# A change to a kernel

A Trainium2 kernel in raw Bass. Each change is traced through the code before it is run; then its result is given, and at the end why.

## The inputs

From the reference program:

~~~python
D_MODEL = 2048
BATCH = 1
SEQ = 256
DEPTH = 1
HEAD_DIM = 128
NSA_HEADS = 8
NSA_KV_HEADS = 2
NSA_GROUP = NSA_HEADS // NSA_KV_HEADS
CMP_BLOCK = 32
CMP_STRIDE = 16
SEL_BLOCK = 64
N_SEL = 16
WINDOW = 512
SEL_QUERY_BLOCK = 64
FORCE_BONUS = 1e4
DSA_HEADS = 8
KV_LATENT = 256
IDX_HEADS = 4
IDX_DIM = 64
DSA_TOPK_MAX = 256
QUERY_BLOCK = 128
GMLP_GROUPS = 8
GMLP_GROUP_DIM = 128
GMLP_WIDTH = GMLP_GROUPS * GMLP_GROUP_DIM
GMLP_CHUNK = 128
N_BRANCHES = 3
BRANCH_WIDTH = D_MODEL // 2
KV_COLS = NSA_KV_HEADS * HEAD_DIM
IN_SPLITS = (NSA_HEADS * HEAD_DIM,
             KV_COLS, KV_COLS,
             KV_COLS, KV_COLS,
             KV_COLS, KV_COLS,
             NSA_HEADS * 3,
             DSA_HEADS * HEAD_DIM,
             KV_LATENT,
             IDX_HEADS * IDX_DIM,
             IDX_DIM,
             IDX_HEADS,
             2 * GMLP_WIDTH,
             N_BRANCHES * D_MODEL)
IN_COLS = sum(IN_SPLITS)
N_GROUPS = 4
EXPERTS_PER_GROUP = 4
~~~

The reference program's inputs, by name, type and shape:

~~~text
x: float32 [1, 256, 2048]
w_in: float32 [1, 2048, 12380]
cmp_w1: float32 [1, 2, 4096, 128]
cmp_w2: float32 [1, 2, 128, 128]
cmp_pe: float32 [1, 2, 32, 128]
w_uk: float32 [1, 8, 256, 128]
w_uv: float32 [1, 8, 256, 128]
kv_norm_g: float32 [1, 256]
gmlp_ln_g: float32 [1, 1024]
gmlp_ln_b: float32 [1, 1024]
gmlp_w_s: float32 [1, 8, 128, 128]
gmlp_b_s: float32 [1, 8, 128]
w_branch: float32 [1, 3, 1024, 2048]
w_out: float32 [1, 2048, 2048]
ln1_g: float32 [1, 2048]
ln1_b: float32 [1, 2048]
router_group_w: float32 [1, 2048, 4]
router_group_b: float32 [1, 4]
router_expert_w: float32 [1, 2048, 16]
router_expert_b: float32 [1, 16]
expert_w_gate: float32 [1, 16, 2048, 512]
expert_w_up: float32 [1, 16, 2048, 512]
expert_w_down: float32 [1, 16, 512, 2048]
ln2_g: float32 [1, 2048]
ln2_b: float32 [1, 2048]
~~~

## The kernel

This version passes the check below. Parts that the changes do not touch are left out, as marked.

~~~python
from contextlib import ExitStack, contextmanager
import numpy as np
import concourse.bass as bass
from concourse import mybir
F32, F32R, I32 = mybir.dt.float32, mybir.dt.float32r, mybir.dt.int32
ALU, ACT, AX = mybir.AluOpType, mybir.ActivationFunctionType, mybir.AxisListType
P = 128
D = 2048
S = 256
T = S // P
KT = D // P
HEADS, KV, HD = 8, 2, 128
GROUP = HEADS // KV
CMP, STRIDE = 32, 16
NC = (S - CMP) // STRIDE + 1
# ... lines 16 to 23 left out
DE = 512
SLOTS = 64
# ... lines 26 to 28 left out
MRAW = 16
MU = 24
# ... lines 31 to 36 left out
C_QB, C_CKV, C_QI, C_KI, C_UV, C_GM = 2584, 3608, 3864, 4120, 4188, 6236
LB = 4
CW, CG = 16, 32
# ... lines 40 to 44 left out
QUADS = KT // 4
# ... lines 46 to 61 left out
def build(nc, A, out):
# ... lines 63 to 66 left out
    def sb(name, shape, dt=F32):
        size = -(-int(np.prod(shape[1:])) * 4 // 32) * 32
        off = offset[0]
        offset[0] += size
        assert offset[0] <= 229344, (name, offset[0])
        made[name] = off
        return at(name, off, shape, dt)
    with ExitStack() as ctx:
        def sem(name):
            return ctx.enter_context(nc.semaphore(name))
        w_in = A["w_in"][0]
        units = []
        def chunk_units(c0):
            for q in range(QUADS):
                src = w_in[q * 512:(q + 1) * 512, c0:c0 + 512].rearrange("(k p) n -> p k n", p=P)
                units.append((src, 4, 512))
        chunks = {}
        def chunk(name, c0):
            chunks[name] = (len(chunks), len(units))
            chunk_units(c0)
# ... lines 87 to 93 left out
        for j in range(2):
            for q in range(2):
                src = A["cmp_w1"][0, j, q * 2048:(q + 1) * 2048, :].rearrange("(l p) m -> p l m", p=P)
                units.append((src, 16, P))
# ... lines 98 to 115 left out
        raw = sb("raw", [P, RAW, UNIT])
        whi = sb("whi", [P, SPLIT, UNIT], F32R)
        wlo = sb("wlo", [P, SPLIT, UNIT], F32R)
        xhi = sb("xhi", [P, KT, S], F32R)
        xlo = sb("xlo", [P, KT, S], F32R)
        acc = sb("acc", [P, T, D])
        o1 = sb("o1", [P, 2, HEADS, S], F32R)
        o2 = sb("o2", [P, 2, HEADS, S], F32R)
        qall = sb("qaT", [P, 2 * HEADS, S])
        made["qbT"] = made["qaT"] + HEADS * S * 4
        qaT, qbT = qall[:, 0:HEADS, :], qall[:, HEADS:, :]
        ksT, kwx = sb("ksT", [P, KV, S]), sb("kwx", [P, KV, CW + S])
        vs, vw = sb("vs", [P, T, KV * HD]), sb("vw", [P, T, KV * HD])
        cT = sb("cT", [P, LAT // P, S])
        ident = sb("ident", [P, P])
        dist = sb("dist", [P, 3 * P])
        ddsa = sb("ddsa", [P, 3 * P])
        distc = sb("distc", [P, T, NC + 1])
        slopes = sb("slopes", [P, HEADS])
        rowok = sb("rowok", [P, 1])
        gall = sb("gall", [P, GROUP, 12])
        sm = sb("sm", [P, T, NSM])
        qst = sb("qst", [P, 2, S])
        sP = sb("sP", [P, 4, 3 * P])
        sC = sb("sC", [P, 2, T, CG])
        pT = sb("pT", [P, 4, 512])
        khT = sb("khT", [P, 2, S])
        vh = sb("vh", [P, 2, T, HD])
        wuk = sb("wuk", [P, 2, 2, HD])
        wuv = sb("wuv", [P, 2, 2, HD])
# ... lines 146 to 151 stand in the diff
        kcT, vcT = at("kcT", R, [P, KV, S]), at("vcT", R + 2048, [P, KV, S])
        XP = CMP * KV * NC
        xpk = at("xpk", R + 4096, [P, XP])
        xpkh = at("xpkh", R + 4096 + 4 * XP, [P, XP], F32R)
        xpkl = at("xpkl", R + 4096 + 8 * XP, [P, XP], F32R)
        xpv = at("xpv", O1, [P, XP])
        xpvh = at("xpvh", O1 + 4 * XP, [P, XP], F32R)
# ... lines 159 to 184 left out
        out_acc = at("out_acc", O2, [P, T, D])
# ... lines 186 to 190 left out
        yhi, ylo = at("yhi", made["qbT"], [P, 2, 512], F32R), at("ylo", made["qbT"] + 4096, [P, 2, 512], F32R)
# ... lines 192 to 197 left out
        mraw = [at(f"mraw{j}", o, [P, UNIT]) for j, o in enumerate(places)]
# ... lines 199 to 206 left out
        ysb = at("ysb", places[ring[(LAST0 + MU - MRAW) % MRAW]], [P, D])
# ... lines 208 to 212 left out
        hh, hT = carve(0, "hh", [P, DE]), carve(0, "hT", [P, DE // P, 2 * SLOTS])
        hot, cmb = carve(0, "hot", [P, T, 2 * SLOTS]), carve(0, "cmb", [P, T, 2 * SLOTS])
        bw = at("bw", made["ksT"], [P, KT, NG + NE])
        wsl, lgT = carve(0, "wsl", [P, S], F32R), carve(0, "lgT", [P, S])
        assert small[0] <= made["ksT"] + 8192
        before, ones = carve(1, "before", [P, P]), carve(1, "ones", [P, P])
# ... lines 219 to 235 left out
        main = [ctx.enter_context(nc.psum_tensor(f"main{j}", [P, 2, 512], F32)) for j in range(2)]
        att = ctx.enter_context(nc.psum_tensor("att", [P, 4, 512], F32))
# ... lines 238 to 268 left out
        silu_ok, h_ok, ht_ps, ht_out, y_ps, y_out, sc_ps, sc_free, y_hi, y_lo = sems("silu_ok h_ok ht_ps ht_out y_ps y_out sc_ps sc_free y_hi y_lo")
# ... lines 270 to 273 left out
        def expert_unit(r, pair, quarters=False):
            e = pair * 2 + r % 2
            if r < 4 * QUADS:
                q, name = r // 4, ("expert_w_gate", "expert_w_up")[r % 4 // 2]
                rows = A[name][0, bass.ds(e, 1), q * 512:(q + 1) * 512, :]
                return rows.rearrange("a (p k) f -> p a (k f)", p=P)
            if quarters:
                c = (r - 4 * QUADS) // 2
# ... lines 282 to 287 stand in the diff
                g = m * MU + r
                j = place(g)
                return j, mbase[j] + 16 * sum(1 for e in range(g + 1) if place(e) == j)
            base = LOOP0 if turns[0] == "loop" else LAST0
            j = ring[(base + r) % MRAW]
            static = sum(1 for e in range(FIRST * MU) if place(e) == j)
            turn = sum(1 for e in range(MU) if ring[(LOOP0 + e) % MRAW] == j)
# ... lines 295 to 312 left out
        def moe_loads(sp):
# ... lines 314 to 320 left out
                sp.wait_ge(pair_done, m + 1)
                for r in range(MU):
                    sp.wait_ge(m_used, m * MU + FIRST * MU + r - MRAW + 1)
                    load_unit(sp, r, (m + FIRST) % PAIRS, ring[(LOOP0 + r) % MRAW])
            for r in range(MU):
                sp.wait_ge(m_used, turns * MU + FIRST * MU + r - MRAW + 1)
                load_unit(sp, r, PAIRS - 1, ring[(LAST0 + r) % MRAW], quarters=True)
# ... lines 328 to 333 stand in the diff
        def moe_pe(pe, residual_T, route):
            bank = main[(NCH + 2) % 2][:, 0, :]
            lt = bank[:, 0:T * 32].rearrange("p (t n) -> p t n", t=T)[:, :, 0:NG + NE]
            pe.wait_ge(lt_out, 1)
            pe.wait_ge(out_free, 3)
            for t in range(T):
                pe.matmul(lt[:, t, :], lgT[:, t * P:(t + 1) * P], fold[:], start=(t == 0), stop=False,
                          skip_group_check=True)
# ... lines 342 to 348 left out
            for t in range(T):
                pe.wait_ge(t_out, 4 + t)
                for kk in range(4):
                    ins = pe.matmul(lt[:, t, :], xT[:, kk, t * P:(t + 1) * P], wr[:, 12 + kk, 0:NG + NE], start=False,
                                    stop=(kk == 3), skip_group_check=True)
# ... lines 354 to 357 left out
            r_ = main[1][:, 0, :]
            flat = sel[:].rearrange("p t e -> p (t e)")
            pe.matmul(r_[:, 0:T * NE], before[:], flat, start=True, stop=False, skip_group_check=True)
            pe.matmul(r_[:, NE:T * NE], ones[:], sel[:, 0, :], start=False, stop=True,
                      skip_group_check=True).then_inc(pos_ps, 1)
            pe.matmul(main[1][:, 1, 0:T * NE], ones[:], flat, start=True, stop=True).then_inc(r_ps, 1)
            keep_warm(pe, 3)
            pe.wait_ge(z_ok, T)
            def gather(q):
                for k in range(4 * q, 4 * q + 4):
                    for t in range(T):
                        ins = pe.matmul(att[:, q, k % 4 * P:(k % 4 + 1) * P], xr[:, t, k * P:(k + 1) * P], hot[:, t, :],
                                        start=(k % 4 == 0 and t == 0), stop=(t == 1), skip_group_check=True)
                ins.then_inc(xg_ps, 1)
            def scatter(c, before):
                pe.wait_ge(y_lo, before * 4 + c + 1)
                for t in range(T):
                    n = 2 * c + t
                    if n >= 2:
                        pe.wait_ge(sc_free, before * 8 + n)
# ... lines 378 to 390 stand in the diff
                def unit(r):
                    j, value = landed_value(r, fixed, turns)
                    return mraw[j], mlanded[j], value
                def gate_up(q):
                    pe.wait_ge(xg_out, 1 + q + m * 4)
                    for w in range(2):
                        for a in range(2):
                            _, landed_, value = unit(4 * q + 2 * w + a)
                            pe.wait_ge(landed_, value)
                        for kk in range(4):
                            k = 4 * q + kk
                            for a in range(2):
                                src = unit(4 * q + 2 * w + a)[0]
                                half = slice(a * SLOTS, (a + 1) * SLOTS)
                                ins = pe.matmul(main[0][half, w, :], xg[:, k, half], src[:, kk * DE:(kk + 1) * DE],
# ... lines 406 to 408 left out
                def put(c):
                    if fixed != 0:
                        scatter(c, m - 1)
# ... lines 412 to 423 left out
                pe.wait_ge(sc_free, 1 + m * 8)
                for t in range(T):
                    pe.transpose(main[1][:, 1, t * P:(t + 1) * P], hot[:, t, :], ident[:])
                for t in range(T):
                    ins = pe.matmul(main[1][:, 1, S:S + 2], cmb[:, t, :], ones[:, 0:2], start=(t == 0), stop=(t == 1),
                                    skip_group_check=True)
# ... lines 430 to 432 left out
                for j in range(2):
                    pe.wait_ge(h_ok, 1 + j + m * 2)
                    if j == 1:
                        pe.wait_ge(wsl_out, 1 + m)
                    for f in range(2):
                        ins = pe.transpose(main[1][:, j, f * P:(f + 1) * P], hh[:, (2 * j + f) * P:(2 * j + f + 1) * P],
                                           ident[:])
# ... lines 440 to 446 stand in the diff
                        for f in range(DE // P):
# ... lines 448 to 459 stand in the diff
                        pe.wait_ge(ht_out, 1 + f // 2 + m * 2)
                    for a in range(2):
                        _, landed_, value = unit(4 * QUADS + 2 * f + a)
                        pe.wait_ge(landed_, value)
                    for c in range(4):
                        for a in range(2):
                            src = unit(4 * QUADS + 2 * f + a)[0]
                            half = slice(a * SLOTS, (a + 1) * SLOTS)
                            ins = pe.matmul(att[half, c, :], hT[:, f, half], src[:, c * 512:(c + 1) * 512],
                                            start=(f == 0), stop=(f == DE // P - 1))
                            if c == 3:
                                ins.then_inc(m_used, 1)
                            elif f == DE // P - 1 and a == 1:
                                ins.then_inc(y_ps, 1)
# ... lines 474 to 480 left out
        def act_tail(act, copy_T):
            copy_T(2)
            act.wait_ge(lt_ps, 1)
            act.activation(lgT[:], att[:, 3, 0:S], ACT.Copy).then_inc(lt_out, 1)
            act.activation(warm[:, 0:1], rowok[:], ACT.Sqrt)
            for t in range(T):
                act.wait_ge(t_ps, 4 + t)
                act.activation(xT[:, :, t * P:(t + 1) * P], att[:, t, :].rearrange("p (k s) -> p k s", s=P),
                               ACT.Copy).then_inc(t_out, 1)
            act.wait_ge(l1_var, 1)
            act.activation(rstd[:], bag[:, :, 1], ACT.Sqrt).then_inc(l1_std, 1)
# ... lines 492 to 501 left out
            def pair_step(m, final):
# ... lines 503 to 509 left out
                act.activation(wsl[:], main[1][:, 1, 0:S], ACT.Copy)
                act.activation(wc[:], main[1][:, 1, S:S + 2], ACT.Copy).then_inc(wsl_out, 1)
                act.wait_ge(m_used, 4 * QUADS + m * MU)
                for j in range(2):
                    cols = slice(j * 256, (j + 1) * 256)
                    act.activation(hh[:, cols], main[0][:, 0, cols], ACT.Silu).then_inc(silu_ok, 1)
                for j in range(2):
# ... lines 517 to 533 stand in the diff
                pair_step(m, False)
                if m == 0:
                    signal_pair()
            act.wait_ge(np_ok, 1)
            turns = act.value_load(runs[0:1, 0:1], min_val=1, max_val=1 + PAIRS * (PASSES - 1))
            with act.Fori(0, turns) as m:
                pair_step(m + FIRST, False)
# ... lines 541 to 544 left out
            act.activation(rstd[:], bag[:, :, 1], ACT.Sqrt).then_inc(l2_std, 1)
        def dve_moe(dve, ch):
# ... lines 547 to 549 left out
            psl = main[(NCH + 2) % 2][:, 0, 0:64].rearrange("p (t n) -> p t n", t=T)[:, :, 0:NG + NE]
            for t in range(T):
                ins = dve.scalar_tensor_tensor(lg[:, t, :], psl[:, t, :], rstd[:, t:t + 1], ein[:, t, :], ALU.mult, ALU.add)
# ... lines 553 to 566 left out
            dve.tensor_tensor(eg[:], lg[:, :, 0:NG], top1[:, :, 0:1].to_broadcast([P, T, NG]), ALU.subtract).then_inc(eg_in, 1)
            link(dve.scalar_tensor_tensor(ein[:], oh1[:], NEG, lg[:], ALU.mult, ALU.add))
            first_max(oh2, ein, top2)
            ohb = oh1[:, :, 0:NG].unsqueeze(3).to_broadcast([P, T, NG, EG])
            dve.tensor_tensor(ed4[:], top2[:, :, 1:], top1[:, :, 1:], ALU.subtract)
            link(dve.tensor_tensor(ein[:], oh1[:], oh2[:], ALU.add))
# ... lines 573 to 577 left out
            dve.tensor_reduce(ed[:], ed4[:], AX.X, ALU.add).then_inc(ed_in, 1)
            dve.wait_ge(pos_ps, 1)
            r_ = main[1][:, 0, :]
            link(dve.tensor_copy(pos[:].rearrange("p t e -> p (t e)"), r_[:, 0:T * NE]))
            def slots(pair, n):
                for t in range(T):
                    for a in range(2):
                        e = bass.ds(pair * 2 + a, 1) if n is not None else slice(a, a + 1)
# ... lines 586 to 588 left out
            def slot_weights(pair, n):
                for t in range(T):
                    for a in range(2):
                        e = bass.ds(pair * 2 + a, 1) if n is not None else slice(a, a + 1)
# ... lines 593 to 596 left out
                pe_ = pos[:, :, bass.ds(pair * 2, 2) if n is not None else slice(0, 2)]
                dve.tensor_scalar(pe_, pe_, float(-SLOTS), None, ALU.add)
            slots(0, None)
            dve.wait_ge(r_ps, T + 1)
            dve.tensor_copy(tot[:].rearrange("p t e -> p (t e)"), main[1][:, 1, 0:T * NE]).then_inc(sc_free, 1)
            dve.wait_ge(sc_free, 1)
            link(dve.tensor_tensor(tot[:, 0, :], tot[:, 0, :], tot[:, 1, :], ALU.add))
# ... lines 604 to 607 left out
            link(dve.tensor_reduce(cnt[:, 0:1], cnt[:, 1:PASSES], AX.X, ALU.add))
            dve.tensor_scalar(runs[:, 0:1], cnt[:, 0:1], 1.0, None, ALU.add).then_inc(np_ok, 1)
            dve.wait_ge(eg_out, 1)
            link(dve.tensor_reduce(gp[:], eg[:], AX.X, ALU.add))
            link(dve.reciprocal(gp[:], gp[:]))
            dve.wait_ge(ed_out, 1)
            link(dve.tensor_scalar(wt1[:], ed[:], 1.0, None, ALU.add))
# ... lines 615 to 620 left out
            for t in range(T):
                ins = dve.scalar_tensor_tensor(ein[:, t, NG:], oh1[:, t, NG:], wt1[:, t:t + 1], oh2[:, t, NG:], ALU.mult, ALU.add)
# ... lines 623 to 628 left out
            def add(m, n, t, cols):
                dve.wait_ge(sc_ps, n + 1 + m * 8)
                dve.tensor_tensor(out_acc[:, t, cols], out_acc[:, t, cols], main[1][:, n % 2, :], ALU.add).then_inc(sc_free, 1)
            def gated(m):
                dve.wait_ge(wsl_out, 1 + m)
                for j in range(2):
                    cols = slice(j * 256, (j + 1) * 256)
# ... lines 636 to 659 stand in the diff
                dve.wait_ge(m_used, once[1] + 1)
                dve.wait_ge(l1_in, 32)
                dve.wait_ge(z_ok, T)
                for t in range(T):
                    for q in range(QUADS):
                        cols = slice(q * 512, (q + 1) * 512)
                        ins = dve.scalar_tensor_tensor(out_acc[:, t, cols].rearrange("p (m k) -> p m k", k=4),
                                                       xr[:, t, cols].rearrange("p (k m) -> p m k", k=4), ALPHA,
                                                       l1g[:, cols].rearrange("p (m k) -> p m k", k=4), ALU.mult, ALU.mult)
                link(ins)
                for t in range(T):
                    ins = dve.scalar_tensor_tensor(out_acc[:, t, :], l1b[:], ALPHA, out_acc[:, t, :], ALU.mult, ALU.add)
# ... lines 672 to 690 left out
            def second(n):
                t, cols = blocks[n]
                dve.wait_ge(centred, n + 1)
                dve.scalar_tensor_tensor(out_acc[:, t, cols], out_acc[:, t, cols], rstd[:, t:t + 1], l2b[:, cols], ALU.mult,
                                         ALU.add).then_inc(out_ok, 1)
            for n, (t, cols) in enumerate(blocks):
                dve.scalar_tensor_tensor(out_acc[:, t, cols], out_acc[:, t, cols], bag[:, t, 0:1], l2g[:, cols], ALU.subtract,
# ... lines 698 to 703 left out
            second(len(blocks) - 1)
        def dve_tail(dve, link, lo_at, merged):
            def residual(c):
# ... lines 707 to 710 left out
                cols = slice(c * 512, (c + 1) * 512)
                for t in range(T):
# ... lines 713 to 717 left out
                    ins = dve.scalar_tensor_tensor(xr[:, t, cols].rearrange("p (k m) -> p k m", k=4),
                                                   x_of(c)[:, t, :].rearrange("p (m k) -> p k m", k=4), ALPHA,
                                                   main[(NCH + c) % 2][:, t, :].rearrange("p (m k) -> p k m", k=4),
                                                   ALU.mult, ALU.add)
                    if c == 3:
                        ins.then_inc(out_free, 1)
                        dve.wait_ge(out_free, 4 + t)
                        ins = dve.bn_stats(bst[:, t, c, :], xr[:, t, cols])
# ... lines 726 to 729 left out
                for t in range(T):
                    ins = dve.bn_stats(bst[:, t, c, :], xr[:, t, cols])
                return ins
            for u in range(U1 + 2, U1 + 16):
# ... lines 734 to 738 left out
                if u == U1 + 12:
                    dve.wait_ge(gw_ok, 1)
                    dve.tensor_reduce(sums[:, 0, :], wr[:, :, 0:NG + NE].rearrange("p k n -> p n k"), AX.X, ALU.add)
                    dve.tensor_reduce(sums[:, 1, :], bw[:].rearrange("p k n -> p n k"), AX.X, ALU.add).then_inc(gs_ok, 1)
# ... lines 743 to 752 left out
            dve.tensor_scalar(bag[:, :, 1], bag[:, :, 1], EPS, None, ALU.add).then_inc(l1_var, 1)
            dve.wait_ge(l1_std, 1)
            link(dve.reciprocal(rstd[:], rstd[:]))
            dve.scalar_tensor_tensor(nmr[:], bag[:, :, 0], -1.0, rstd[:], ALU.mult, ALU.mult).then_inc(l1_mul, 1)
# ... lines 757 to 764 left out
        def _(sp):
            def load_x(q):
                cols = slice(q * 512, (q + 1) * 512)
                sp.dma_start(xin[:, :, cols], A["x"][0].rearrange("(t p) d -> p t d", p=P)[:, :, cols]).then_inc(x_in[q], 16)
            def load(u, slot, src, k, n, turn=None):
# ... lines 770 to 775 left out
                sp.dma_start(view(raw, slot, k, n)[:, :, 0:width], src).then_inc(landed[slot], 16)
# ... lines 777 to 790 left out
            for b, n in enumerate(BR):
                with sp.Fori(0, 4) as i:
                    for j in range(UB):
                        u = U0 + b * 4 * UB + j
                        if j < QUADS:
                            src = w_in[j * 512:(j + 1) * 512, bass.ds(C_GM + n * D + i * 512, 512)]
                        else:
                            q = j - QUADS
                            col = (i + 4) % 4 * 512
                            src = A["w_branch"][0, n, q * 512:(q + 1) * 512, bass.ds(col, 512)]
# ... lines 801 to 812 left out
            for c in range(4):
                for q in range(QUADS):
# ... lines 815 to 821 left out
                    src = A["w_out"][0, q * 512:(q + 1) * 512, c * 512:(c + 1) * 512]
                    load(u, u % RAW, src.rearrange("(k p) n -> p k n", p=P), 4, 512)
            moe_loads(sp)
            for n, (t, cols) in enumerate(blocks):
                sp.wait_ge(out_ok, n + 1)
                sp.dma_start(out[0, t * P:(t + 1) * P, cols], out_acc[:, t, cols]).then_inc(out_done, 16)
            sp.wait_ge(out_done, 16 * len(blocks))
        @block.gpsimd
        def _(pool):
# ... lines 831 to 861 left out
            for t in range(T):
                pool.wait_ge(v_nrm, t + 1)
                ch.link(pool.tensor_tensor(vt[:, t, :], vt[:, t, :], lng[:], ALU.mult))
                pool.tensor_tensor(vt[:, t, :], vt[:, t, :], lnb[:], ALU.add).then_inc(v_ok, 1)
# ... lines 866 to 885 left out
        def _(pe):
# ... lines 887 to 906 left out
            def tokens(o, k, t, bh, bl, start, stop, skip=False):
                cols = slice(t * P, (t + 1) * P)
# ... lines 909 to 1026 left out
            for j, (xh, xl) in enumerate(((xpkh, xpkl), (xpvh, xpvl))):
                pe.wait_ge(xp_lo, j + 1)
                for q in range(2):
                    u = w1u + 2 * j + q
                    wh, wl = view(whi, u % SPLIT, 16, P), view(wlo, u % SPLIT, 16, P)
                    for l in range(0, 16, LB):
                        if l % 8 == 0:
                            half_ready(u, l // 8)
                        cols = slice((q * 16 + l) * KV * NC, (q * 16 + l + LB) * KV * NC)
# ... lines 1036 to 1069 left out
            def spatial(u):
                if u == last("qb1"):
# ... lines 1072 to 1075 left out
                    for g in range(GG):
                        for c in range(T):
                            ins = pe.matmul(att[:, g // 2, (g % 2 * T + c) * P:(g % 2 * T + c + 1) * P],
                                            vt[:, c, g * HD:(g + 1) * HD], wsT[:, g, :], start=True, stop=True,
                                            skip_group_check=True)
# ... lines 1081 to 1084 left out
            def scores(n_done, nsa):
                pe.wait_ge(q_st, n_done + (0 if nsa else 1))
                for a in range(2):
                    for q in range(T):
                        n, rows = (q + 1) * P, qst[:, a, q * P:(q + 1) * P]
                        if nsa:
                            c0 = q * (CW + P)
                            pe.matmul(att[:, 2 * a, c0 + CW:c0 + CW + n], rows, ksT[:, a, 0:n], start=(q == 0), stop=True,
                                      skip_group_check=True)
                            ins = pe.matmul(att[:, 2 * a + 1, c0:c0 + CW + n], rows, kwx[:, a, 0:CW + n], start=(q == 0),
                                            stop=True, skip_group_check=True)
                        else:
                            ins = pe.matmul(att[:, a, q * P:q * P + n], rows, khT[:, a, 0:n], start=(q == 0), stop=True,
                                            skip_group_check=True)
# ... lines 1099 to 1109 left out
            def values(n_done, nsa):
                pe.wait_ge(p_out, n_done)
                for a in range(2):
                    o = att[:, a, 0:S]
                    for s_ in range(2 if nsa else 1):
                        seg = 2 * a + s_ if nsa else a
                        for st in range(T):
# ... lines 1117 to 1120 left out
                            ins = pe.matmul(o if st == 0 else o[:, P:S], v,
                                            pT[:, seg, 0:S] if st == 0 else pT[:, seg, S:3 * P],
                                            start=(s_ == 0 and st == 0), stop=not nsa and st == 1,
                                            skip_group_check=True)
# ... lines 1125 to 1128 left out
            def latent_kv(i, n_done):
                for a in range(2):
# ... lines 1131 to 1135 left out
                    for st in range(T):
                        for c in range(LAT // P):
                            ins = pe.matmul(att[:, 3, (a * T + st) * HD:(a * T + st + 1) * HD],
                                            cT[:, c, st * P:(st + 1) * P], wuv[:, a, c, :],
                                            start=(a == 0 and st == 0 and c == 0), stop=(c == 1),
                                            skip_group_check=True)
# ... lines 1142 to 1153 left out
            def step(b, i):
                ub, it = U0 + b * 4 * UB, 4 * b
                src = (o1, o2, o1)[b]
                g, y = NCH % 2, (NCH + 1) % 2
                for j in range(UB):
# ... lines 1159 to 1167 left out
                    for kk in range(4):
                        for t in range(T):
# ... lines 1170 to 1172 left out
                            else:
                                k = 4 * (j - QUADS) + kk
                                cols = slice(t * P, (t + 1) * P)
# ... lines 1176 to 1223 left out
            for c in range(4):
# ... lines 1225 to 1227 left out
                for q in range(QUADS):
# ... lines 1229 to 1234 left out
                    for j in range(4 * T):
                        kk, t = (j % 4, j // 4) if last_unit else (j // T, j % T)
                        k = 4 * q + kk
                        cols = slice(t * P, (t + 1) * P)
# ... lines 1239 to 1264 left out
        def _(act):
            act.dma_start(pein[:], A["cmp_pe"][0].rearrange("a l d -> (a l) d")).then_inc(pe_in, 16)
            def hi(u, slot, turn=None, n=UNIT, wait=None):
# ... lines 1268 to 1271 left out
                act.activation(whi[:, u % SPLIT, 0:n], raw[:, slot, 0:n], ACT.Copy).then_inc(hi_done, 1)
            def hi_at(u):
                if u == SMALL:
                    act.wait_ge(gn_in, 16)
                if u in HALVED:
# ... lines 1277 to 1279 left out
                    for cols, done in ((slice(0, UNIT // 2), part_hi), (slice(UNIT // 2, UNIT), hi_done)):
                        act.activation(whi[:, u % SPLIT, cols], raw[:, u % RAW, cols], ACT.Copy).then_inc(done, 1)
                    return
                hi(u, u % RAW, n=(KT * NSM if u == SMALL else UNIT), wait=u - SPLIT + 1 if u >= SPLIT else None)
            def evacuate(name):
# ... lines 1285 to 1288 left out
                if name == "small":
                    act.activation(smT[0:NSM, :], ps[0:NSM, 0, 0:S], ACT.Copy).then_inc(chunk_out, 1)
                elif name == "ckv":
                    act.activation(flat(ctm[:]), ps[:, 1, :], ACT.Copy).then_inc(ach, 1)
                    act.activation(flat(qiT[:]), ps[:, 0, :], ACT.Copy).then_inc(chunk_out, 1)
                elif name == "kcvc":
                    act.activation(flat(kcT[:]), ps[:, 0, :], ACT.Copy)
                    act.activation(flat(vcT[:]), ps[:, 1, :], ACT.Copy).then_inc(chunk_out, 1)
                elif name in ("slc", "win"):
                    k_, v_ = (ksT[:], vs) if name == "slc" else (kwx[:, :, CW:], vw)
                    act.activation(k_, ps[:, 0, :].rearrange("p (a s) -> p a s", a=KV), ACT.Copy)
                    act.activation(flat(v_[:]), ps[:, 1, :], ACT.Copy).then_inc(chunk_out, 1)
# ... lines 1301 to 1320 left out
            def extra(u):
                if u == 7:
                    act.wait_ge(pe_ps, 1)
                    act.activation(peT[:], att[:, 2, 0:2 * CMP], ACT.Copy).then_inc(pe_out, 1)
# ... lines 1325 to 1335 left out
                if u == 12:
                    for j, (a, b) in enumerate(((xpk, xpkh), (xpv, xpvh))):
                        act.wait_ge(xp_sum, j + 1)
                        act.activation(b[:], a[:], ACT.Copy).then_inc(xp_hi, 1)
                if u == last("slc") + 3:
                    act.wait_ge(c_ps, 1)
                    act.activation(cT[:].rearrange("p c s -> p (c s)"), att[:, 2, :], ACT.Copy).then_inc(c_out, 1)
# ... lines 1343 to 1359 left out
                if u == last("win") + 2:
                    act.wait_ge(cc_ps, 1)
                    act.activation(kwx[:, :, 0:NC], att[:, 3, 0:KV * NC].rearrange("p (a n) -> p a n", a=KV),
                                   ACT.Copy).then_inc(cc_out, 1)
# ... lines 1364 to 1367 left out
                if u == last("win") + 3:
                    for j in range(2):
                        act.wait_ge(ws_ps, j + 1)
                        act.activation(wsT[:, 4 * j:4 * j + 4, :].rearrange("p g t -> p (g t)"), att[:, j, :],
                                       ACT.Copy).then_inc(ws_out, 1)
                if u == last("v1") + 4:
                    act.wait_ge(v_var, 1)
                    act.activation(rstd[:], bag[:, :, 1], ACT.Sqrt).then_inc(v_std, 1)
            def x_part(j):
                act.wait_ge(x_ps, j + 1)
                act.activation(xhi[:, 2 * j:2 * j + 2, :].rearrange("p k s -> p (k s)"),
                               att[:, j % 4, :], ACT.Copy).then_inc(x_hi, 1)
# ... lines 1380 to 1383 left out
            def queries(h):
                for a in range(2):
                    src = qall[:, GROUP * a + h, :] if isinstance(h, int) else \
# ... lines 1387 to 1413 left out
            act.activation(o1[:, 0].rearrange("p h s -> p (h s)"), mixt[:].rearrange("p g s -> p (g s)"),
                           ACT.Copy).then_inc(oc_hi, 1)
# ... lines 1416 to 1429 left out
            def merged(c):
                for j in (2 * c, 2 * c + 1):
                    act.wait_ge(m_ps, j + 1)
                    act.activation(mhi[:, 2 * j:2 * j + 2, :].rearrange("p k s -> p (k s)"), att[:, j % 4, :],
                                   ACT.Copy).then_inc(m_hi, 1)
            def step(b, i):
# ... lines 1436 to 1442 left out
                for j in range(UB):
                    u = U0 + b * 4 * UB + j + 2
                    hi(u, u % RAW, turn=u // RAW + i * (UB // RAW), wait=u - 1 + i * UB)
                    if b == 0:
                        if j == 1:
                            exps(i, 1 + i, True)
                        if j == 3:
                            act.wait_ge(p_ps, 1 + i)
                            act.activation(pT[:, :, 0:3 * P], att[:, :, 0:3 * P], ACT.Copy)
                            act.activation(pT[:, 0, 3 * P:4 * P], att[:, 0, 3 * P:4 * P], ACT.Copy).then_inc(p_out, 1)
                    if b == 1:
                        if j == 0:
                            act.wait_ge(kv_ps, 1 + i)
                            act.activation(khT[:].rearrange("p a s -> p (a s)"), att[:, 2, :], ACT.Copy).then_inc(kh_out, 1)
                        if j == 1:
                            exps(i, 5 + i, False)
                        if j == 3:
                            act.wait_ge(p_ps, 5 + i)
                            act.activation(pT[:, 0:2, 0:3 * P], att[:, 0:2, 0:3 * P], ACT.Copy).then_inc(p_out, 1)
# ... lines 1462 to 1480 left out
            def copy_T(c):
                act.wait_ge(t_ps, c + 1)
                act.activation(xT[:].rearrange("p k s -> p (k s)"), att[:, 0:2, :].rearrange("p a s -> p (a s)"),
                               ACT.Copy).then_inc(t_out, 1)
            for u in range(U1 + 2, U1 + 16):
# ... lines 1486 to 1490 left out
                if u == U1 + QUADS + 3:
                    act.wait_ge(gb_ps, 1)
                    act.activation(gbT[:].rearrange("p (a q k) -> p a q k", a=2, k=4),
                                   att[:, 2, 0:2 * KT].rearrange("p (k a q) -> p a q k", k=4, a=2),
                                   ACT.Copy).then_inc(gb_out, 1)
            act_tail(act, copy_T)
        @block.vector
        def _(dve):
            ch = Chain(dve, dch)
            link = ch.link
            def lo(u, slot, value, n=UNIT):
                dve.wait_ge(hi_done, value)
                dve.tensor_tensor(wlo[:, u % SPLIT, 0:n], raw[:, slot, 0:n], whi[:, u % SPLIT, 0:n].bitcast(F32),
                                  ALU.subtract).then_inc(lo_done, 1)
            def lo_at(u):
                if u in HALVED:
                    for cols, made_, value, done in ((slice(0, UNIT // 2), part_hi, 4 + HALVED.index(u), part_lo),
                                                     (slice(UNIT // 2, UNIT), hi_done, u + 1, lo_done)):
                        dve.wait_ge(made_, value)
                        dve.tensor_tensor(wlo[:, u % SPLIT, cols], raw[:, u % RAW, cols], whi[:, u % SPLIT, cols].bitcast(F32),
                                          ALU.subtract).then_inc(done, 1)
# ... lines 1512 to 1520 left out
            def extra(u):
# ... lines 1522 to 1540 left out
                if u == 8:
                    dve.wait_ge(c_ssq, 2)
                    dve.tensor_scalar(ssq[:], ssq[:], 1.0 / LAT, EPS, ALU.mult, ALU.add).then_inc(c_var, 1)
# ... lines 1544 to 1574 left out
                if u == 13:
                    for j, (a, b, c) in enumerate(((xpk, xpkh, xpkl), (xpv, xpvh, xpvl))):
                        dve.wait_ge(xp_hi, j + 1)
                        dve.tensor_tensor(c[:], a[:], b[:].bitcast(F32), ALU.subtract).then_inc(xp_lo, 1)
# ... lines 1579 to 1586 left out
                if u == last("v1") + 3:
# ... lines 1588 to 1595 left out
                    dve.tensor_scalar(bag[:, :, 1], bag[:, :, 1], EPS, None, ALU.add).then_inc(v_var, 1)
# ... lines 1597 to 1615 left out
            def x_part(j):
                dve.wait_ge(x_hi, j + 1)
                dst = (slice(None), slice(2 * j, 2 * j + 2))
                dve.tensor_tensor(xlo[dst].rearrange("p k s -> p (k s)"), att[:, j % 4, :],
                                  xhi[dst].rearrange("p k s -> p (k s)").bitcast(F32), ALU.subtract).then_inc(x_lo, 1)
            def first_part(k):
# ... lines 1622 to 1625 left out
                cols = slice(k * 512, (k + 1) * 512)
# ... lines 1627 to 1646 left out
            dve.tensor_tensor(o1[:, 1].rearrange("p h s -> p (h s)"), mixt[:].rearrange("p g s -> p (g s)"),
                              o1[:, 0].rearrange("p h s -> p (h s)").bitcast(F32), ALU.subtract).then_inc(step_free, 1)
            def softmax_in(i, n_done, nsa):
                dve.wait_ge(s_ps, n_done)
                dd = dist if nsa else ddsa
                for a in range(2):
                    sl = slopes[:, bass.ds(4 * a + i, 1)]
                    for q in range(T):
                        if nsa:
                            o = sP[:, 2 * a:2 * a + 2, P:3 * P] if q else sP[:, 2 * a:2 * a + 2, 0:P]
                            c0 = q * (CW + P)
# ... lines 1658 to 1691 left out
            def merged(c):
                for j in (2 * c, 2 * c + 1):
                    dve.wait_ge(m_hi, j + 1)
                    dst = (slice(None), slice(2 * j, 2 * j + 2))
                    dve.tensor_tensor(mlo[dst].rearrange("p k s -> p (k s)"), att[:, j % 4, :],
                                      mhi[dst].rearrange("p k s -> p (k s)").bitcast(F32), ALU.subtract).then_inc(m_lo, 1)
            def step(b, i):
                def update(u):
# ... lines 1700 to 1705 left out
                    else:
                        link(dve.tensor_tensor(sig[:], sig[:], y[:], ALU.mult))
                        dve.tensor_tensor(a_, a_, sig[:], ALU.add).then_inc(step_free, 1)
# ... lines 1709 to 1760 left out
~~~

## The check

Each version is built for the chip and then run in the instruction-level simulator with its race detector on. The run must end, and the outputs must be finite and agree with the reference within bounds. A version can fail by a data race, a semaphore race, a deadlock, NaN or inf, wrong values, a read of memory that it has not written, or a refusal by the build. The simulator fills memory that was never written with NaN and refuses most reads of bytes that still belong to an earlier tile. The race detector takes semaphore waits and drains, with what follows from them, as order. Queue order serves between TensorE's matmuls and transposes, except in the row-tile case below; on another engine it does not order a compute instruction's write after an earlier compute instruction's read, whatever the distance. It also counts as data races, when nothing orders them, two engines on one PSUM bank and 32-partition quadrant, reads included; two matmuls from different row tiles of one tiling mode into one bank and quadrant; and two Pool instructions in which different Q7 cores both read or both write the same 16 partitions, the cores being counted from each operand's start partition. A wait on an engine's compute instruction covers its earlier compute instructions. Most reads of SBUF or PSUM bytes last written under another tensor's name are refused, padding included.

## Change 1, to the kernel above

~~~diff
--- before.py
+++ after.py
@@ -146,6 +146,7 @@
         sig = sb("sig", [P, T, 512])
         mx, rs = sb("mx", [P, 12]), sb("rs", [P, 12])
         bst, bag = sb("bst", [P, T, 4, 6]), sb("bag", [P, T, 2])
+        bst2 = sb("bst2", [P, T, 8, 6])
         rstd, ssq = sb("rstd", [P, T]), sb("ssq", [P, T])
         R, O1, O2 = made["acc"], made["o1"], made["o2"]
         xin = at("xin", R, [P, T, D])
@@ -282,6 +283,7 @@
                 return A["expert_w_down"][0, bass.ds(e, 1), :, c * 512:(c + 1) * 512].rearrange("a (f p) n -> p (a f) n", p=P)
             kf = (r - 4 * QUADS) // 2
             return A["expert_w_down"][0, bass.ds(e, 1), kf * P:(kf + 1) * P, :].rearrange("a p d -> p a d")
+        pieces = [(0, 0, 512), (1, 0, 512), (2, 0, 512), (3, 0, 256), (3, 256, 256)]
         blocks = [(n % T, slice(n // T * 512, (n // T + 1) * 512)) for n in range(4 * T)]
         def landed_value(r, m, turns):
             if m is not None:
@@ -328,6 +330,8 @@
             sp.wait_ge(acc_ok, 1)
             for dst, name in ((l2g, "ln2_g"), (l2b, "ln2_b")):
                 sp.dma_start(dst[:], A[name].to_broadcast([P, D])).then_inc(l2_in, 16)
+        def y_of(d):
+            return att[:, d, 0:pieces[d][2]] if d < 4 else main[0][:, 0, 0:pieces[d][2]]
         def keep_warm(pe, n):
             for _ in range(n):
                 pe.matmul(att[:, 3, 0:P], ident[:], ident[:], start=True, stop=True, skip_group_check=True)
@@ -378,13 +382,15 @@
                     rows = wsl[:, t * P:(t + 1) * P]
                     pe.matmul(main[1][:, n % 2, :], rows, yhi[:, c % 2, :], start=True, stop=False)
                     pe.matmul(main[1][:, n % 2, :], rows, ylo[:, c % 2, :], start=False, stop=True).then_inc(sc_ps, 1)
-            def last_scatter(c, m):
-                pe.wait_ge(y_out, 1 + c)
-                for n in range(T * c, T * c + T):
-                    t, cols = blocks[n]
-                    if n >= 2:
-                        pe.wait_ge(sc_free, m * 8 + n)
-                    pe.matmul(main[1][:, n % 2, :], wsl[:, t * P:(t + 1) * P].bitcast(F32), ysb[:, cols],
+            def last_scatter(d, m):
+                if pieces[d][2] == 512:
+                    return scatter(d, m)
+                c, c0, w = pieces[d]
+                pe.wait_ge(y_out, d - 2)
+                for t in range(T):
+                    n = 2 * d + t
+                    pe.wait_ge(sc_free, m * 8 + n)
+                    pe.matmul(main[1][:, n % 2, 0:w], wsl[:, t * P:(t + 1) * P].bitcast(F32), ysb[:, c0:c0 + w],
                               start=True, stop=True).then_inc(sc_ps, 1)
             def step(m, turns=None):
                 fixed = m if turns is None else None
@@ -440,7 +446,7 @@
                     ins.then_inc(ht_ps, 1)
                 if turns is not None and turns[0] == "last":
                     pe.wait_ge(ht_out, 2 + m * 2)
-                    for c in range(4):
+                    for d, (c, c0, w) in enumerate(pieces):
                         for a in range(2):
                             _, landed_, value = unit(4 * QUADS + 2 * c + a)
                             pe.wait_ge(landed_, value)
@@ -448,12 +454,13 @@
                             for a in range(2):
                                 src = unit(4 * QUADS + 2 * c + a)[0]
                                 half = slice(a * SLOTS, (a + 1) * SLOTS)
-                                ins = pe.matmul(att[half, c, :], hT[:, f, half], src[:, f * 512:(f + 1) * 512],
-                                                start=(f == 0), stop=(f == DE // P - 1))
+                                ins = pe.matmul(y_of(d)[half], hT[:, f, half],
+                                                src[:, f * 512 + c0:f * 512 + c0 + w], start=(f == 0),
+                                                stop=(f == DE // P - 1), skip_group_check=True)
                         ins.then_inc(y_ps, 1)
-                        if c:
-                            last_scatter(c - 1, m)
-                    last_scatter(3, m)
+                        if d:
+                            last_scatter(d - 1, m)
+                    last_scatter(len(pieces) - 1, m)
                     return
                 for f in range(DE // P):
                     if f % 2 == 0:
@@ -517,17 +524,19 @@
                     act.wait_ge(ht_ps, 1 + j + m * 2)
                     act.activation(hT[:, 2 * j:2 * j + 2, :].rearrange("p f s -> p (f s)"), main[1][:, j, 0:256],
                                    ACT.Copy).then_inc(ht_out, 1)
-                for c in range(4):
-                    if c < 3 or final:
+                for c in range(3 if final else 4):
+                    if c < 3:
                         act.wait_ge(y_ps, 1 + c + m * 3)
                     else:
                         act.wait_ge(m_used, MU + m * MU)
-                    if final:
-                        act.activation(ysb[:, c * 512:(c + 1) * 512], att[:, c, :], ACT.Copy).then_inc(y_out, 1)
-                    else:
-                        if c >= 2:
-                            act.wait_ge(sc_ps, 2 * (c - 1) + m * 8)
-                        act.activation(yhi[:, c % 2, :], att[:, c, :], ACT.Copy).then_inc(y_hi, 1)
+                    if c >= 2:
+                        act.wait_ge(sc_ps, 2 * (c - 1) + m * 8)
+                    act.activation(yhi[:, c % 2, :], att[:, c, :], ACT.Copy).then_inc(y_hi, 1)
+                if final:
+                    for d in (3, 4):
+                        c, c0, w = pieces[d]
+                        act.wait_ge(y_ps, 1 + d + m * 3)
+                        act.activation(ysb[:, c0:c0 + w], y_of(d), ACT.Copy).then_inc(y_out, 1)
             def signal_pair():
                 act.activation(warm[:, 0:1], rowok[:], ACT.Copy).then_inc(pair_done, 1)
             for m in range(FIRST):
@@ -636,24 +645,37 @@
                     dve.wait_ge(silu_ok, 1 + j + m * 2)
                     dve.scalar_tensor_tensor(hh[:, cols], hh[:, cols], wc[:, 0:1], main[0][:, 1, cols], ALU.mult,
                                              ALU.mult).then_inc(h_ok, 1)
+            def low_part(c, m):
+                dve.wait_ge(y_hi, 1 + c + m * 4)
+                dve.tensor_tensor(ylo[:, c % 2, :], att[:, c, :], yhi[:, c % 2, :].bitcast(F32), ALU.subtract).then_inc(y_lo, 1)
             def put(m):
                 for c in range(4):
-                    dve.wait_ge(y_hi, 1 + c + m * 4)
-                    dve.tensor_tensor(ylo[:, c % 2, :], att[:, c, :], yhi[:, c % 2, :].bitcast(F32),
-                                      ALU.subtract).then_inc(y_lo, 1)
+                    low_part(c, m)
                     for b in ([], [0], [1], [2, 3])[c]:
                         for t in range(T):
                             add(m, 2 * b + t, t, slice(b * 512, (b + 1) * 512))
+            def final_add(d, m):
+                c, c0, w = pieces[d]
+                cols = slice(c * 512 + c0, c * 512 + c0 + w)
+                for t in range(T):
+                    n = 2 * d + t
+                    dve.wait_ge(sc_ps, n + 1 + m * 8)
+                    dve.tensor_tensor(out_acc[:, t, cols], out_acc[:, t, cols], main[1][:, n % 2, 0:w], ALU.add).then_inc(sc_free, 1)
+                for t in range(T):
+                    dve.wait_ge(sc_free, 2 * d + t + 2 + m * 8)
+                    for g in range((c * 512 + c0) // 256, (c * 512 + c0 + w) // 256):
+                        ins = dve.bn_stats(bst2[:, t, g, :], out_acc[:, t, g * 256:(g + 1) * 256])
+                return ins
             def final_adds(m):
-                for n, (t, cols) in enumerate(blocks):
-                    add(m, n, t, cols)
-                    if n % T == T - 1:
-                        for e in range(n - T + 1, n + 1):
-                            dve.wait_ge(sc_free, e + 2 + m * 8)
-                            ins = dve.bn_stats(bst[:, blocks[e][0], e // T, :], out_acc[:, blocks[e][0], blocks[e][1]])
+                low_part(0, m)
+                for c in (1, 2):
+                    low_part(c, m)
+                    final_add(c - 1, m)
+                for d in range(2, len(pieces)):
+                    ins = final_add(d, m)
                 link(ins)
                 for t in range(T):
-                    ins = dve.bn_aggr(bag[:, t, :], bst[:, t].rearrange("p a b -> p (a b)"))
+                    ins = dve.bn_aggr(bag[:, t, :], bst2[:, t].rearrange("p a b -> p (a b)"))
                 link(ins)
                 dve.tensor_scalar(bag[:, :, 1], bag[:, :, 1], EPS, None, ALU.add).then_inc(l2_var, 1)
             def start_sum():
~~~

### Trace

1. Hunks in order.
 - `bst2 = sb("bst2", [P, T, 8, 6])`: a new SBUF tensor, 2·8·6·4 = 384 bytes.
 - `pieces`: five output pieces, three of 512 columns, then two halves of block 3.
 - `y_of(d)`: att bank d for d<4, `main[0][:, 0, 0:256]` for d=4.
 - `last_scatter`: pieces 0-2 go through `scatter` (yhi, ylo, `y_lo`); pieces 3-4 read `ysb` after `y_out`.
 - Last-step loop: five pieces, five `y_ps`.
 - `last_scatter(d - 1)` now trails by piece.
 - ACT: the final step writes yhi for c=0..2 (`y_hi`) and `ysb` for d=3,4.
 - DVE: `low_part`, `final_add`, statistics in `bst2`, `final_adds` reordered.

2. Does `bst2` fit? Some of the sizes (RAW, SPLIT and the left-out allocations) are not shown, so no total can be formed. Growth is 384 bytes, already a multiple of 32. Aliases printed use `made[...]`, so a shift of `rstd` and `ssq` moves nothing that is counted by hand here.

3. y_ps counts. Earlier pairs give three each, so the base is 3m. PE issues y0, y1, scatter0, y2, scatter1, y3, scatter2, y4, scatter3, scatter4. The values after the pieces are 3m+1 to 3m+5. ACT waits `1 + c + m * 3` for c=0,1,2 and `1 + d + m * 3`, that is 3m+4 and 3m+5. All five match their producers, and only PE increments this semaphore in the printed lines.

4. Is `main[0][:, 0]` free for y4? It held the gate product, read by `act.activation(hh[:, cols], main[0][:, 0, cols], ACT.Silu)`. PE passes `pe.wait_ge(ht_out, 2 + m * 2)` before any y. The `ht_out` copies follow both Silu instructions on ACT, and a wait on an ACT instruction covers its earlier ones. DVE reads only `main[0][:, 1, ...]`, and PE took `h_ok` for both halves. No reader shares the bank with y4.

5. PSUM flags in y. For each piece the two experts write partitions 0-63 and 64-127. The Trainium skill says a first matmul clears written bits for its bank in the quadrants that it writes, so a=0 and a=1 with `start=(f == 0)` do not clear each other. Piece 3 starts in bank 3 and piece 4 in another bank, so neither clears the other's bits. The four f steps accumulate in each.

6. Do y0-y3 overwrite data still being read from pair m-1? Step m calls `scatter(c, m - 1)` through `put(c)`, waiting for `y_lo` up to (m-1)·4+4. Each `low_part` read the att bank after ACT's `y_hi`. Those scatters precede y on the PE queue, so both readers are finished.

7. yhi slots in the final step. ACT c=0 writes yhi[:, 0], last read by scatter c=2 of pair m-1 and by DVE. The wait on 3m+1 of `y_ps` covers the earlier PE scatter, which had waited for that `y_lo`; c=1 is the same. For c=2, ACT waits `sc_ps` 8m+2: pairs before gave 8m, and scatter0 gives two. Its DVE reader gave `y_lo` before scatter0 ran, so that read closes as well.

8. ylo slots. `low_part(2, m)` writes ylo[:, 0], read by scatter0. It waits for `y_hi` 4m+3, which ACT gave after `sc_ps` 8m+2; additionally final_add(0) ran before it with waits on sc_ps 8m+1 and 8m+2. For `low_part(0)` and `low_part(1)`, `put(m-1)` ended with adds that waited for `sc_ps` up to 8m. Nothing reads the slots at that point.

9. sc_free arithmetic. The `tot` copy gives 1 and every pair 8, so the base is 8m+1. After add n the value is 8m+n+2. Scatter n reuses the bank of add n-2, which ends at 8m+n, exactly the waited value. For n=2 that is add 0; for n=6, add 4; for n=8, add 6; for n=9, add 7. n=0,1 do not wait, but PE earlier waited `sc_free` 1+8m and `ht_out` 2+2m, which cover the last adds and the last hT copies out of main[1].

10. Can the new order deadlock? DVE runs low0, low1, add piece 0, low2, add piece 1, then pieces 2-4.
 - scatter0 needs low0 only. y0 and y1 need no DVE work after `ht_out`.
 - scatter1 needs low1 and adds 0,1. Both are ahead of low2.
 - low2 needs y_hi 3, which needs y2 and scatter0. PE has issued both before scatter1.
 - scatter2 needs low2 and adds 2,3; y3 precedes it and frees ACT for d=3.
 - scatter3 needs `y_out` 1 and adds 4,5; scatter4 needs `y_out` 2 and adds 6,7.
 Each wait is fed by work earlier in this chain.

11. `y_out` now counts two: d=3 waits 1 and d=4 waits 2, matching ACT's two increments. Is every read byte of `ysb` written under that name? ACT writes ysb[:, 0:256] and ysb[:, 256:512]; PE reads the same `c0:c0 + w` ranges. The slot is that of unit MU-MRAW = 8. Units 9-23 take the other 15 slots, and PE used unit 8 in gate/up before the `y_ps` that ACT waits for.

12. Operands. The scatter uses F32R wsl with F32R yhi/ylo as earlier pairs do, and the halves use `wsl...bitcast(F32)` with F32 `ysb`. wsl is the transposed `hot`. Weight slices `f * 512 + c0` to `+ w` lie inside each 512-column quarter. Widths agree: 512 or 256 into `main[1][:, n % 2, 0:w]`.

13. Statistics. Piece 0 gives groups 0,1; piece 1, 2,3; piece 2, 4,5; piece 3 covers 1536/256 = 6; piece 4 gives 7. All 16 records of bst2 are written, with equal counts of 256. bn_stats for t waits `sc_free` 2d+t+2+8m, its own add. `link(ins)` after the last bn_stats covers the earlier ones before bn_aggr reads 48 values.

14. Bank overlap in flight: ACT reads att bank c while DVE reads a bank already signalled by `y_hi`; PE writes a later att bank or main[1]. main[1] alternates by n, under `sc_ps` and `sc_free`. No shared bank is found.

15. yhi and ylo now live later, at `made["qbT"]`. Could the l2g/l2b DMA, gated by `acc_ok`, land there? The places of l2g and l2b are left out, so nothing is decided.

16. Weighing: no printed line shows a fault. The riskiest new access is y4 in `main[0]` bank 0, closed by `pe.wait_ge(ht_out, 2 + m * 2)`; next is the reuse of yhi, closed by `act.wait_ge(sc_ps, 2 * (c - 1) + m * 8)`. The unseen homes of l2g and l2b and the space total remain the doubts. The forecast is that the version passes.

Verdict before the run: it passes the check (chance of passing: 82 in 100).

### Result

The version passed the check. It also gave the right result on a Trainium2 chip.

## Why change 1 passed

A near version failed with a data race:

~~~text
PsumBankConflict: PSUM bank conflict (core 0): Activation READ(att) and the earlier PE WRITE(att) both use PSUM bank 7, partitions 0-31, and nothing orders them: the earlier instruction is PE instruction #5979 and engine Activation is only synchronized with PE instructions through #5968.
Prior Instruction I-6656 :  PE Matmult out=[dt.float32@att_set+1792:[[2048, 64], [1, 256]]] in=[dt.float32@mraw11_145_set+1792:[[2048, 128], [1, 256]], dt.float32@hT_155_set+384:[[512, 128], [1, 64]]] start_tensor_calc=False stop_tensor_calc=True tile_size=(128, 64) tile_position=(0, 0) 
[cut]
~~~

From that version to this one:

~~~diff
--- before.py
+++ after.py
@@ -331,4 +331,6 @@
             for dst, name in ((l2g, "ln2_g"), (l2b, "ln2_b")):
                 sp.dma_start(dst[:], A[name].to_broadcast([P, D])).then_inc(l2_in, 16)
+        def y_of(d):
+            return att[:, d, 0:pieces[d][2]] if d < 4 else main[0][:, 0, 0:pieces[d][2]]
         def keep_warm(pe, n):
             for _ in range(n):
@@ -453,5 +455,5 @@
                                 src = unit(4 * QUADS + 2 * c + a)[0]
                                 half = slice(a * SLOTS, (a + 1) * SLOTS)
-                                ins = pe.matmul(att[half, c, c0:c0 + w], hT[:, f, half],
+                                ins = pe.matmul(y_of(d)[half], hT[:, f, half],
                                                 src[:, f * 512 + c0:f * 512 + c0 + w], start=(f == 0),
                                                 stop=(f == DE // P - 1), skip_group_check=True)
@@ -535,5 +537,5 @@
                         c, c0, w = pieces[d]
                         act.wait_ge(y_ps, 1 + d + m * 3)
-                        act.activation(ysb[:, c0:c0 + w], att[:, c, c0:c0 + w], ACT.Copy).then_inc(y_out, 1)
+                        act.activation(ysb[:, c0:c0 + w], y_of(d), ACT.Copy).then_inc(y_out, 1)
             def signal_pair():
                 act.activation(warm[:, 0:1], rowok[:], ACT.Copy).then_inc(pair_done, 1)
~~~

The tight place is piece 4, the second half of output block 3. ACT is released for piece 3 by `act.wait_ge(y_ps, 1 + d + m * 3)`, and PE goes on to scatter 2 and piece 4 with no wait for that copy. The passing version stays legal because `y_of(d)` sends piece 4 to `main[0][:, 0, 0:256]`, a different bank. That bank's last reader, the Silu, is behind `pe.wait_ge(ht_out, 2 + m * 2)`, since ACT copies hT after it.

The near version wrote piece 4 to `att[half, c, c0:c0 + w]`, columns 256 to 511 of the bank holding piece 3. The message shows this write: `att_set+1792` is 3·512 + 256, and `hT` offset 384 is f = 3, with stop set. The text of the ACT read is cut, but it is the piece 3 copy: the piece 4 copy waits for a `y_ps` count that piece 4's last matmul gives, so it would be ordered after this write. PE #5968 plus four scatter matmuls plus seven of piece 4 gives #5979, if only those are counted.

The deciding rule comes from the check and from the PSUM page of the Trainium skill: two engines may not share a bank and 32-partition quadrant at once, even at disjoint columns. On chip the page reports error status and wrong reads; no run of the near version on a chip is shown.

The trace in hindsight. Steps 4 and 5 decided it: piece 4 goes to "another bank", and `ht_out` frees it. Neither states the piece 3 read against the piece 4 write, the hazard that the near version hit.

Step 14 is false: "PE writes a later att bank or main[1]". While ACT may still read piece 3, PE writes piece 4 to `main[0][:, 0, 0:256]`, and ACT later reads that bank for d = 4. The other recounted values hold: `y_ps` to 3m+5, `sc_free` 8m+n+2 after add n, 16 statistics records.

Steps 2 and 15 rested on left-out sizes and places. The pass settles that the space fits and that the check finds no clash of l2g or l2b with yhi and ylo.

To carry over. When a matmul output is split into pieces so that one piece is copied out while the next is computed, check that consecutive pieces lie in different PSUM banks; disjoint columns of one bank are not enough.
